# A change to a kernel

A Trainium2 kernel in raw Bass for eight cores. Each change is traced through the code before it is run; then its result is given, and at the end why.

## The inputs

From the reference program:

~~~python
D_MODEL = 1024
BATCH = 1
SEQ = 512
DEPTH = 1
N_META = 16
N_HEADS = 16
N_KV_HEADS = 4
HEAD_DIM = 64
Q_GROUP = N_HEADS // N_KV_HEADS
WINDOW = 128
BLOCK = 128
SSM_WIDTH = D_MODEL // 2
SSM_GROUP_CH = 16
SSM_GROUPS = SSM_WIDTH // SSM_GROUP_CH
SSM_STATE = 64
N_DIR = 2
DT_MIN = 1e-3
DT_MAX = 1e-1
D_FF = 2816
EPS = 1e-6
NEG = -1e30
ATTN_Q = N_HEADS * HEAD_DIM
ATTN_KV = N_KV_HEADS * HEAD_DIM
SPLITS = [ATTN_Q, ATTN_Q + ATTN_KV, ATTN_Q + 2 * ATTN_KV,
          ATTN_Q + 2 * ATTN_KV + SSM_WIDTH,
          ATTN_Q + 2 * ATTN_KV + SSM_WIDTH + D_MODEL]
IN_COLS = ATTN_Q + 2 * ATTN_KV + SSM_WIDTH + 2 * D_MODEL
kernel_name = "hybrid_s5_swa_macaron_encoder"
~~~

The reference program's inputs, by name, type and shape, before any split over the cores:

~~~text
x: float32 [1, 512, 1024]
meta_tokens: float32 [16, 1024]
ffn1_norm: float32 [1, 1024]
ffn1_w_gate: float32 [1, 1024, 2816]
ffn1_w_up: float32 [1, 1024, 2816]
ffn1_w_down: float32 [1, 2816, 1024]
mix_norm: float32 [1, 1024]
w_in: float32 [1, 1024, 4096]
ssm_lam_re: float32 [1, 2, 32, 64]
ssm_lam_im: float32 [1, 2, 32, 64]
ssm_log_dt: float32 [1, 2, 32]
ssm_b_re: float32 [1, 2, 32, 64, 16]
ssm_b_im: float32 [1, 2, 32, 64, 16]
ssm_c_re: float32 [1, 2, 32, 16, 64]
ssm_c_im: float32 [1, 2, 32, 16, 64]
ssm_d: float32 [1, 512]
ssm_w_glu: float32 [1, 512, 512]
attn_sink: float32 [1, 16]
w_branch_ssm: float32 [1, 512, 1024]
w_branch_attn: float32 [1, 1024, 1024]
w_out: float32 [1, 1024, 1024]
ffn2_norm: float32 [1, 1024]
ffn2_w_gate: float32 [1, 1024, 2816]
ffn2_w_up: float32 [1, 1024, 2816]
ffn2_w_down: float32 [1, 2816, 1024]
final_norm: float32 [1024]
~~~

## The kernel

This version passes the check below. Parts that the changes do not touch are left out, as marked.

~~~python
import math
from contextlib import ExitStack
import numpy as np
import concourse.bass as bass
from concourse import mybir
F32 = mybir.dt.float32
F32R = mybir.dt.float32r
ALU = mybir.AluOpType
ACT = mybir.ActivationFunctionType
AX = mybir.AxisListType
CORES = 8
P = 128
# ... lines 13 to 15 left out
T = META + SEQ
# ... lines 17 to 25 left out
HALVES = [slice(0, KD // 2), slice(KD // 2, KD)]
# ... lines 27 to 33 left out
GROUPS, STATE, CH = 32, 64, 16
SSM = GROUPS * CH
KS = SSM // P
GB = P // CH
CHUNK = 8
NCH = T // CHUNK
OCH = OWN // CHUNK
# ... lines 41 to 82 left out
LAGS = 2 * CHUNK - 1
# ... lines 84 to 89 left out
MADE = [*range(1, KS), 0]
# ... lines 91 to 107 left out
    slot, before, last = [], [], {}
# ... lines 109 to 113 left out
        before.append(last.get(n, OPENED[n] if n in (S_HI, S_HI + 1, S_X) else None))
# ... lines 115 to 133 left out
def build(nc, tokens, key_distance, ssm_mask, ffn1_norm, ffn1_w_gate, ffn1_w_up, ffn1_w_down, mix_norm, w_in,
# ... lines 135 to 137 left out
    with ExitStack() as ctx:
        def sb(name, shape, dt=F32, stack=ctx):
            return stack.enter_context(nc.sbuf_tensor(name, shape, dt))
# ... lines 141 to 163 left out
        k_odd = probs_area[:, 0:LAGS * 4 * CH].rearrange("p (l q c) -> p l q c", l=LAGS, q=4)
# ... lines 165 to 175 left out
        own_group = sb("own_group", [P, GB, CH])
# ... lines 177 to 200 left out
        kern = sb("kern", [P, 2, GB, CHUNK, CH], stack=made)
        with ExitStack() as s1:
# ... lines 203 to 206 left out
            lags = sb("lags", [P, KS, LAGS, CH], stack=s1)
            cT = sb("cT", [P, KS, 2, P], stack=s1)
            cpw = sb("cpw", [P, 2, GROUPS, CHUNK], stack=s1)
            t1 = sb("t1", [P, 2, T], stack=s1)
            t2 = sb("t2", [P, 2, T], stack=s1)
            bb = sb("bb", [P, 3, GB, CH], stack=s1)
            bb_pair = sb("bb_pair", [P, 2, GB, 2, CH], stack=s1)
# ... lines 214 to 220 left out
        bpw = prm[:, 0:2 * CHUNK].rearrange("p r g -> p (r g)").rearrange("p (q g k) -> p q g k", q=2, g=GROUPS)
        bpw_made = tmp[:].rearrange("p q k -> p (q k)")[:, 0:2 * GROUPS * CHUNK]
# ... lines 223 to 226 left out
        with ExitStack() as s2:
            w1b = [w1[:]]
            W = kern[:].rearrange("p q g s c -> p (q g s c)").rearrange("p (n g t k) -> p n g t k", n=4, g=GB, t=CHUNK)
            scan_tmp = sb("scan_tmp", [P, 4, GB, NCH], stack=s2)
            ta, tb = scan_tmp[:, 0:2], scan_tmp[:, 2:4]
            uT = scan_tmp[:].rearrange("p q g k -> p (q g k)").rearrange("p (b s k) -> p b s k", b=KS, s=CHUNK)
            U = sb("U", [P, GROUPS, NCH], stack=s2)
            w1b.append(sb("w1b", [P, 2, GB, P], stack=s2)[:])
            q_area = sb("q_area", [P, LAGS * 4 * CH + 9 * GB // 2 * CH], stack=s2)
            ev_q = q_area[:, 0:2 * 512].rearrange("p (b n) -> p b n", b=2)
            k_even = q_area[:, 0:LAGS * 4 * CH].rearrange("p (l q c) -> p l q c", l=LAGS, q=4)
            c_pair = q_area[:, LAGS * 4 * CH:].rearrange("p (n j q c) -> p n j q c", n=3, j=GB // 2, q=3)
            uo = sb("uo", [P, KS, CHUNK, OCH], stack=s2)
# ... lines 240 to 278 left out
        u_dram = nc.dram_tensor("u_regroup", [KS, GB, CH, CHUNK, NCH], F32, kind="Internal").ap()
# ... lines 280 to 296 left out
        u_mm, u_ready, k_mm, k_ready, v_ready = (sem(n) for n in ("u_mm", "u_ready", "k_mm", "k_ready", "v_ready"))
        u_out, u_in = ([sem(f"{n}{i}") for i in (0, 1)] for n in ("u_out", "u_in"))
# ... lines 299 to 314 left out
        F, B = slice(0, STATE), slice(STATE, P)
        def tile(t):
            return slice(t * P, min((t + 1) * P, T))
# ... lines 318 to 372 left out
        def _(sp):
# ... lines 374 to 397 left out
            for half in (0, 1):
                cols = slice(half * D // 2, (half + 1) * D // 2)
# ... lines 400 to 455 left out
        def _(pool):
# ... lines 457 to 494 left out
            step(pool.affine_select(out=own_group[:], in_=own_group[:], compare_op=ALU.is_ge, fill=0.0, base=0,
                                    pattern=[[-CH, GB], [0, CH]], channel_multiplier=1))
            step(pool.affine_select(out=own_group[:], in_=own_group[:], compare_op=ALU.is_ge, fill=0.0, base=CH - 1,
                                    pattern=[[CH, GB], [0, CH]], channel_multiplier=-1))
# ... lines 499 to 544 left out
            ts(tn(M0), tn(A_), 0.35, ALU.is_le)
            ts(tn(M1), tn(A_), -0.35, ALU.is_ge)
            tt(tn(M0), tn(M0), tn(M1), ALU.mult)
            ts(tn(M1), tn(M0), -1.0, ALU.mult, 1.0, ALU.add)
            pool.wait_ge(act_small_done, 2)
            ts(tn(EXPA), tn(EXPA), 1.0, ALU.subtract)
            tt(tn(EXPA), tn(EXPA), tn(M1), ALU.mult)
            tt(tn(E1), tn(E1), tn(M0), ALU.mult)
            tt(tn(E1), tn(E1), tn(EXPA), ALU.add)
            tt(tn(COSM1), tn(SINH), tn(SINH), ALU.mult)
            ts(tn(COSM1), tn(COSM1), -2.0, ALU.mult)
            ts(tn(COS), tn(COSM1), 1.0, ALU.add)
            ts(tn(ER), tn(E1), 1.0, ALU.add)
            tt(tn(LBR), tn(ER), tn(COS), ALU.mult)
            tt(tn(LBI), tn(ER), tn(SINR), ALU.mult)
            tt(tn(X_), tn(E1), tn(COS), ALU.mult)
            tt(tn(X_), tn(X_), tn(COSM1), ALU.add)
            tt(tn(DEN), tn(LR), tn(LR), ALU.mult)
            tt(tn(M0), tn(LI), tn(LI), ALU.mult)
            tt(tn(DEN), tn(DEN), tn(M0), ALU.add)
            tt(tn(CR), tn(X_), tn(LR), ALU.mult)
            tt(tn(M0), tn(LBI), tn(LI), ALU.mult)
            tt(tn(CR), tn(CR), tn(M0), ALU.add)
            tt(tn(CI), tn(LBI), tn(LR), ALU.mult)
            tt(tn(M0), tn(X_), tn(LI), ALU.mult)
            tt(tn(CI), tn(CI), tn(M0), ALU.subtract)
            tt(tn(R8), tn(ER), tn(ER), ALU.mult)
            tt(tn(R8), tn(R8), tn(R8), ALU.mult)
            tt(tn(R8), tn(R8), tn(R8), ALU.mult)
            powers(PW, tn(LBR), tn(LBI))
            u1, u2, tmp2 = [tn(COS), tn(SINR)], [tn(X_), tn(U2I)], [tn(M0), tn(M1)]
            cmul(u2, u1, u1, tmp2)
            cmul(u1, u2, u2, tmp2)
            cmul(u2, u1, u1, tmp2)
            powers(UB, u2[0], u2[1])
            powers(UA, tn(UB + 8), tn(UB + 17))
            pool.sem_inc(powers_ready, 1)
            for i in range(KS):
                if i + 1 < KS:
                    pool.wait_ge(ct_mm, i + 1)
                    pool.wait_ge(bb_ready, i + 1)
                    state_params(i + 1)
                pool.wait_ge(phase_ready, i + 1)
                pool.dma_start(phase_dram[MADE[i]], sums[:]).then_inc(phase_kept, 16)
                if i < KS - 1:
                    pool.wait_ge(w1_ev, 2 * i + 2)
                    pool.dma_start(w1_dram[MADE[i]], w1_row).then_inc(w1_kept, 16)
            def spread_decay(i):
                par = i % 2
                after(pool, sx_ready, i - 1)
                step(pool.tensor_copy(decay[:, par],
                                      prm[:, R8, i * GB:(i + 1) * GB].unsqueeze(2).to_broadcast([P, GB, NCH])))
                pool.memset(decay[:, par, :, 0:1], 0.0).then_inc(decay_ready, 1)
            def input_kernel_in(i):
                after(pool, sin_mm, 2 * i - 2)
                pool.dma_start(w1b[i % 2].rearrange("p q g n -> p (q g n)"), w1_dram[i]).then_inc(w1_in[i % 2], 16)
            def phases_in(i):
                after(pool, sx_ready, i - 1)
                pool.dma_start(eb[:, i % 2].rearrange("p q g k -> p (q g k)"), phase_dram[i]).then_inc(phase_in[i % 2], 16)
            def lag_blocks(i):
                after(pool, y_mm, i - 1)
                pool.tensor_tensor((k_even, k_odd)[i % 2],
                                   lags[:, MADE.index(i)].unsqueeze(2).to_broadcast([P, LAGS, 4, CH]),
                                   group_pick[:].unsqueeze(1).unsqueeze(3).to_broadcast([P, LAGS, 4, CH]), ALU.mult)
            def pair_c(i):
                after(pool, y_mm, i)
                for n in (0, 1):
                    pool.tensor_copy(c_pair[:, n, :, 0::2, :],
                                     cT[:, MADE.index(i), n].rearrange("p (j q c) -> p j q c", j=GB // 2, q=2))
                pool.tensor_scalar(c_pair[:, 2, :, 0::2, :],
                                   cT[:, MADE.index(i), 1].rearrange("p (j q c) -> p j q c", j=GB // 2, q=2),
                                   -1.0, None, ALU.mult).then_inc(c_paired, 1)
            token_rstd(1)
            pool.wait_ge(chunk_done, C_U)
            all_kept(pool)
            phases_in(0)
            input_kernel_in(1)
            phases_in(1)
            spread_decay(0)
            spread_decay(1)
# ... lines 625 to 630 stand in the diff
            lag_blocks(0)
            pair_c(0)
            input_kernel_in(3)
            phases_in(2)
            spread_decay(2)
            pool.wait_ge(chunk_done, C_V + 1)
            lag_blocks(1)
            phases_in(3)
            spread_decay(3)
            pair_c(1)
            lag_blocks(2)
            pair_c(2)
            lag_blocks(3)
            pair_c(3)
            for s in own:
                pool.wait_ge(s["var_ready"], 1)
                pool.tensor_tensor(rstd_o[:], var_o[:], expo[:], ALU.pow).then_inc(s["rstd_ready"], 1)
        @block.tensor
        def _(pe):
            def chunk_ready(c):
                if in_parts(c):
                    pe.wait_ge(w_hi, part_of(c) + 2)
                    pe.wait_ge(w_lo, part_of(c) + 2)
                else:
                    pe.wait_ge(w_loaded[SLOT[c]], LOAD * FILLS[c])
            def half_of(k):
                return slice(k % 2 * OWN, (k % 2 + 1) * OWN)
            def stand(bank, c, t0, nk, x_hi, x_lo, ready=None, from_k=0, beside=None, every=1):
                for k in range(nk):
                    if ready is not None:
                        pe.wait_ge(ready, from_k + k + 1)
                    cols = slice((t0 + every * k) * P, (t0 + every * k + 1) * P)
                    for n, (w, xt) in enumerate(((hi(c), x_hi), (hi(c), x_lo), (left(c), x_hi))):
                        for a in (0, 1):
                            ins = pe.matmul(PS[:, bank + a, 0:HALF], w[:, cols],
                                            xt[:, k, a * HALF:(a + 1) * HALF],
                                            start=k == 0 and n == 0, stop=k == nk - 1 and n == 2)
                        if beside is not None and 3 * k + n < 3 * nk - 1:
                            beside(3 * k + n)
                return ins
            def stream(bank, c, x, nk, first, last):
                for k in range(nk):
                    ins = pe.matmul(PS[half_of(k), bank, :], x(k), raw(c)[:, k * 512:(k + 1) * 512],
                                    start=first and k < 2, stop=last and k >= nk - 2)
                return ins
            def wide(banks, c, x, k0, width=D, to=0):
                for n, bank in enumerate(banks):
                    cols = slice(n * 512, min((n + 1) * 512, width))
                    o = to if cols.stop - cols.start < 512 else 0
                    for k in (0, 1):
                        ins = pe.matmul(PS[half_of(k), bank, o:o + cols.stop - cols.start], x(2 * k0 + k),
                                        raw(c)[:, k * width + cols.start:k * width + cols.stop], start=k0 == 0, stop=k0 == 3)
                return ins
            def turn(b):
                pe.wait_ge(ev_ready, b + 1)
                for j in range(4):
                    o = TR_COL[b] + j * OWN
                    for h in (0, 1):
                        cols = slice((2 * j + h) * OWN, (2 * j + h + 1) * OWN)
                        ins = pe.matmul(PS[half_of(h), TR_BANK[b], o:o + OWN], (ev_q if b < B_GATE else ev)[:, b % 2, cols], fold[:], start=True, stop=True)
                ins.then_inc(tr_mm, 1)
            def sum_squares(n):
                s = norms[n]
                pe.wait_ge(s["sum_ready"], KD + 1)
                for t in range(FULL + 1):
                    cols = tile(t)
                    ins = pe.matmul(PS[0:cols.stop - cols.start, ssq_bank(n), t:t + 1], ssum[:, cols], ones[:, 0:1],
                                    start=True, stop=True)
                ins.then_inc(s["ssq_mm"], 1)
            def spread_rstd(n):
                s = norms[n]
                pe.wait_ge(s["diag_ready"], 1)
                for t in range(FULL):
                    pe.matmul(PS[:, 6, tile(t)], ones[:], diag[:, t, :], start=True, stop=True)
                pe.matmul(PS[:, 7, 0:REST], ones[0:REST, :], diag[0:REST, FULL, 0:REST], start=True, stop=True
                          ).then_inc(s["bcast_mm"], 1)
            def ssm_evacuated(c):
                for i, stage in ssm_slots(c):
                    if stage == 0:
                        pe.wait_ge(ct_ev, i + 1)
# ... lines 711 to 730 left out
            def ssm_lags(c, h):
                banks = ssm_banks(c)
                for i, stage in ssm_slots(c):
# ... lines 734 to 737 left out
                    for ri in (0, 1):
                        for j in range(GB // 2):
                            for dr, part in enumerate((B, F)):
                                pe.matmul(PS[2 * CH * j:2 * CH * (j + 1), banks[dr], 0:P],
# ... lines 742 to 845 left out
            def value_tile(t):
                bank, o = value_at(t)
                back = slice(T - WINDOW, T)
# ... lines 849 to 866 left out
            def ssm_input(i):
                par = i % 2
                after(pe, w1_in[par], 16 * ((i + 1) // 2))
                pe.wait_ge(u_in[i // 2], 16 * CHUNK)
                after(pe, sin_ev, 6 * i)
                for ri, bank in ((0, 6), (1, 0)):
                    for g in range(GB):
                        for part in (F, B):
                            ins = pe.matmul(PS[part, bank + g // 4, (g % 4) * NCH:(g % 4 + 1) * NCH],
                                            w1b[par][:, ri, g, part], U[:, i * GB + g, :], start=True, stop=True)
                    ins.then_inc(sin_mm, 1)
            def ssm_output(i):
# ... lines 879 to 882 left out
                for lag in (0, *range(1 - CHUNK, 0), *range(1, CHUNK)):
                    n, t0, s0 = CHUNK - abs(lag), max(lag, 0), max(-lag, 0)
                    for h in (0, 1):
                        part = slice(h * OWN, (h + 1) * OWN)
                        pe.matmul(PS[part, 4, i * OWN + t0 * OCH:i * OWN + (t0 + n) * OCH],
                                  (k_even, k_odd)[i % 2][part, lag + CHUNK - 1].rearrange("p q c -> p (q c)"),
                                  uo[part, i, s0:s0 + n, :].rearrange("p s k -> p (s k)"), start=lag == 0, stop=False)
                pe.wait_ge(ahead_ready, i + 1)
                for m in (0, 1):
                    for n, c in enumerate((0, 0, 1, 2)):
                        for j in range(GB // 2):
                            ins = pe.matmul(PS[2 * CH * j:2 * CH * (j + 1), 4, i * OWN:(i + 1) * OWN],
# ... lines 895 to 898 left out
            def scores(t):
# ... lines 900 to 903 left out
                for n in range(3):
                    for b in (0, 1):
                        part = slice(b * DH, (b + 1) * DH)
# ... lines 907 to 916 left out
            def values(t):
# ... lines 918 to 921 left out
                dims = slice((2 * a + b) * DH, (2 * a + b + 1) * DH)
                for j in range(KTILES):
                    for r in (0, 1):
                        own = slice(r * OWN, (r + 1) * OWN)
# ... lines 926 to 1068 left out
        def _(act):
# ... lines 1070 to 1098 left out
            def ssm_kernels(c, stages):
                banks = ssm_banks(c)
                for i, stage in ssm_slots(c):
# ... lines 1102 to 1113 left out
                    if stage == 6:
# ... lines 1115 to 1117 left out
                        for dr, dst, src in ((0, 0, CH), (1, 8 * CH, 0)):
                            act.activation(lags[:, i].rearrange("p l c -> p (l c)")[:, dst:dst + 7 * CH], PS[:, banks[dr], src:src + 7 * CH], ACT.Copy
                                           ).then_inc(krow_ev, 1)
            def late_constants():
                with nc.allow_non_contiguous_dma("gains and parameters, a few KB"):
                    for n, g in enumerate((mix_norm[0], ffn2_norm[0], final_norm)):
                        act.dma_start(gains[:, n + 1, :], g.rearrange("(k p) -> p k", p=P)).then_inc(const_loaded, 16)
                    act.wait_ge(consts_made, 1)
                    act.dma_start(dskip[:], ssm_d[0].rearrange("(b p) -> p b", p=P)).then_inc(const_loaded, 16)
                    for b in (0, 1):
                        act.dma_start(negsink[b * OWN:(b + 1) * OWN, :],
                                      attn_sink.rearrange("o (t b) -> b o t", b=2)[b].to_broadcast([OWN, TILES])
                                      ).then_inc(const_loaded, 16)
                act.dma_start(mask[:], ssm_mask).then_inc(const_loaded, 16)
            def up_step(f):
                c, b = c_up(f), f % 2
                if f > 1:
                    split_hi(c + 1)
                if f == 0:
                    act.wait_ge(lam_tr, 1)
                    act.activation(prm[:, LR:LI + 1].rearrange("p q g -> p (q g)"), PS[:, 5, 0:2 * GROUPS], ACT.Copy)
                    act.activation(tn(DT), PS[:, 5, 2 * GROUPS:3 * GROUPS], ACT.Exp).then_inc(act_small_done, 1)
                    late_constants()
                    split_hi(c + 2)
                    rstd_out(0)
                ssm_kernels(c, (0,))
                act.wait_ge(gate_scaled, f + 1)
                act.activation(t1[:, b], t1[:, b], ACT.Silu).then_inc(silu_done, 1)
                ssm_kernels(c, (4, 6))
                act.wait_ge(gg_ready, f + 1)
                if f == FH:
                    act.wait_ge(chunk_done, c_down(0, KD - 1) + 1)
                act.activation(gh[:, f % FH, :], t2[:, b], ACT.Copy).then_inc(gh_ready, 1)
            def down_step(half, m):
                c = c_down(half, m)
                split_hi(c + 1)
                ssm_kernels(c, (0, 4, 6))
                if half == 1:
                    norm_hi(1, m, down_added, KD + m + 1)
                    norm_square(1, m)
            with nc.allow_non_contiguous_dma("gains and parameters, a few KB"):
                act.dma_start(gains[:, 0, :], ffn1_norm[0].rearrange("(k p) -> p k", p=P)).then_inc(gain_loaded, 16)
                for q, lam in enumerate((ssm_lam_re, ssm_lam_im)):
                    act.dma_start(lam_raw[:, q], lam[0].rearrange("d g p -> g d p")).then_inc(lam_loaded, 16)
                act.dma_start(dt_raw, ssm_log_dt[0].rearrange("d g -> g d")).then_inc(lam_loaded, 16)
            act.wait_ge(consts_made, 1)
            act.activation(first_copy[:], expo[:], ACT.Copy)
            act.wait_ge(gain_loaded, 16)
            for k in range(KD):
                if k == KD - 1:
                    act.wait_ge(w_loaded[SLOT[0]], LOAD)
                    act.activation(hi(0)[:, KD * P:CW], raw(0)[:, KD * P:CW], ACT.Copy).then_inc(w_hi, 1)
                if k % 2:
                    act.wait_ge(x_tr, k + 1)
                    act.wait_ge(x_even, k // 4 * 2 + 1)
                    act.activation(hT[:, k, 0:FULL * P], PS[:, x_bank(k), :], ACT.Copy).then_inc(x_odd, 1)
                    norm_hi(0, k, x_odd, k // 2 + 1)
                else:
                    norm_hi(0, k, x_even, k // 2 + 1)
                if k == 3:
                    act.wait_ge(half_loaded, 16)
                    act.activation(hi(0)[:, 0:KD * P], raw(0)[:, 0:KD * P], ACT.Copy).then_inc(w_hi, 1)
                    norm_square(0, 0)
                    norm_square(0, 1)
                if k == 5:
                    norm_square(0, 2)
            norm_square(0, 3)
            split_hi(1)
            for k in range(KD // 2, KD):
                norm_square(0, k)
            for half in (0, 1):
                for f in range(half * FH, (half + 1) * FH):
                    up_step(f)
                    if f == 1:
                        act.wait_ge(const_loaded, 112)
                        act.wait_ge(act_small, 1)
                        act.activation(tn(EXPA), tn(A_), ACT.Exp)
                        act.activation(tn(SINH), tn(RH), ACT.Sin)
                        act.activation(tn(SINR), tn(R_), ACT.Sin).then_inc(act_small_done, 1)
                for m in range(KD):
                    down_step(half, m)
            def regroup_out(i):
# ... lines 1200 to 1217 stand in the diff
            all_kept(act)
# ... lines 1219 to 1225 stand in the diff
                    act.wait_ge(sin_mm, 2 * i + ri + 1)
                    def src(part):
                        return PS[part, bank:bank + 2, 0:4 * NCH].rearrange("p a (g k) -> p a g k", g=4)
                    def dst(part, cols):
                        return sin_[part, i % 2, ri, :, cols].rearrange("p (a g) k -> p a g k", a=2)
                    act.activation(dst(F, slice(0, NCH - OCH)), src(F)[:, :, :, OCH:NCH], ACT.Copy).then_inc(sin_ev, 1)
                    act.activation(dst(F, slice(NCH - OCH, NCH)), src(F)[:, :, :, 0:OCH], ACT.Copy).then_inc(sin_ev, 1)
                    act.activation(dst(B, slice(None, None, -1)), src(B), ACT.Copy).then_inc(sin_ev, 1)
            def queries(a):
                act.wait_ge(tr_mm, a + 1)
                act.activation(qT[:, a].rearrange("p r n -> p (r n)"), PS[:, TR_BANK[a], 0:QG * OWN], ACT.Copy,
                               scale=DH ** -0.5).then_inc(q_ready, 1)
            def gates_out(n):
                act.wait_ge(tr_mm, B_GATE + n + 1)
                act.activation(gsig[:, 4 * n:4 * (n + 1), :].rearrange("p m n -> p (m n)"),
                               PS[:, TR_BANK[B_GATE + n], 0:4 * OWN], ACT.Copy).then_inc(gates_ev, 1)
            def y_out():
                act.wait_ge(y_mm, KS)
                act.activation(y1, PS[:, 4, 0:KS * OWN], ACT.Copy).then_inc(y_ev, 1)
            def exps(t):
                act.wait_ge(negm_ready, t + 1)
                row = sc[:, t % 3, :]
                act.activation(row, row, ACT.Exp, bias=negm[:, t:t + 1], accum_out=rs[:, t:t + 1])
                act.activation(sk[:, t:t + 1], sk[:, t:t + 1], ACT.Exp).then_inc(exp_done, 1)
            def values_out():
                act.wait_ge(rk_mm, 1)
                act.wait_ge(chunk_done, C_V + 1)
                act.activation(rcol[:, FULL + 1:FULL + 3], PS[:, 5, 256:258], ACT.Copy).then_inc(rk_ready, 1)
                act.wait_ge(rk_ready, 1)
                for t in range(KTILES):
                    bank, o = value_at(t)
                    ins = act.activation(vt[:, t, :], PS[:, bank, o:o + KVH * DH], ACT.Copy, scale=value_rstd(t))
                ins.then_inc(v_ready, 1)
            queries(0)
            queries(1)
            state_inputs(0)
            state_inputs(1)
            values_out()
            state_inputs(2)
            evacuate(B_GATE)
            evacuate(B_GATE + 1)
            state_inputs(3)
            gates_out(0)
            gates_out(1)
            exps(0)
            y_out()
            for t in range(TILES):
                if t + 1 < TILES:
                    exps(t + 1)
                if t == 2:
                    evacuate(B_GATE + 2)
                    evacuate(B_GATE + 3)
                if t in (3, 4):
                    gates_out(t - 1)
                act.wait_ge(t_mm, t + 1)
                after(act, pv_mm, t - 1)
                act.activation(pt[:, t % 2].rearrange("p j n -> p (j n)"), PS[:, 7, 0:KEYS], ACT.Copy).then_inc(pt_act, 1)
                if t == 1:
                    act.wait_ge(gelu_arg, 1)
                    act.activation(arg[:], arg[:], ACT.Exp, scale=-GELU_SCALE).then_inc(gelu_exp, 1)
                if t == TILES - 1:
                    evacuate(B_GLU)
            act.wait_ge(pv_mm, TILES)
            act.activation(yas[:], PS[:, 4, :].rearrange("p (m n) -> p m n", m=KD), ACT.Copy).then_inc(yas_ready, 1)
            act.wait_ge(tr_mm, B_GLU + 1)
            act.activation(sig[:].rearrange("p b n -> p (b n)"), PS[:, 5, KS * OWN:2 * KS * OWN], ACT.Sigmoid).then_inc(glu_sig, 1)
            act.activation(gsig, gsig, ACT.Sigmoid).then_inc(gates_sig, 1)
            for b in (B_BA, B_BA + 1, B_BS, B_BS + 1, B_OUT, B_OUT + 1):
                evacuate(b)
            for p in range(PAIRS):
                act.wait_ge(tr_mm, gate_block(p) + 1)
                after(act, gg2, p - 1)
                gate = slice(0, 4 * OWN if p < PAIRS - 1 else 2 * OWN)
                act.activation(f1[:, p % 2, gate], PS[:, TR_BANK[gate_block(p)], gate], ACT.Silu).then_inc(silu2, 1)
            for n in (0, 1):
                evacuate(B_DOWN2 + n)
        @block.vector
        def _(ve):
            link = Chain(ve, dve_chain)
            def as_f32(ap):
# ... lines 1306 to 1347 left out
            big = [P, GB // 2, CHUNK, CH]
            def table(k):
                return [prm[:, k + 9 * q:k + 9 * q + 9] for q in (0, 1)]
            def ssm_setup():
# ... lines 1352 to 1359 left out
                for q in (0, 1):
                    for dst, part, order in ((cpw, F, slice(1, 9)), (cpw, B, slice(8, 0, -1)),
                                             (by_state, F, slice(7, None, -1)), (by_state, B, slice(0, 8))):
# ... lines 1363 to 1365 left out
            halves = [slice(h * GB // 2, (h + 1) * GB // 2) for h in (0, 1)]
            t4 = [tmp[:, q, 0:GB * P // 2].rearrange("p (g s c) -> p g s c", g=GB // 2, s=CHUNK) for q in (0, 1)]
            def b_bar(i):
                gs = slice(MADE[i] * GB, (MADE[i] + 1) * GB)
                ve.wait_ge(ssm_in, i * 128 + 128)
                after(ve, lag_mm, i)
                coef = [prm[:, k, gs].unsqueeze(2).to_broadcast([P, GB, CH]) for k in (CR, CI)]
# ... lines 1373 to 1379 left out
            def own_lag0(i):
# ... lines 1381 to 1385 left out
                ve.tensor_reduce(lags[:, i, CHUNK - 1, :], own.rearrange("p (g c) -> p c g", g=GB), AX.X, ALU.add
                                 ).then_inc(lag0_ready, 1)
                ve.wait_ge(lag0_ready, i + 1)
            def phases(i):
                gs = slice(MADE[i] * GB, (MADE[i] + 1) * GB)
# ... lines 1391 to 1393 left out
                cmul([phase[:, q].rearrange("p g (j l) -> p g j l", l=8) for q in (0, 1)],
                     [ua[q][:, :, gs].rearrange("p j g -> p g j").unsqueeze(3).to_broadcast(es) for q in (0, 1)],
                     [ub[q][:, 0:8, gs].rearrange("p l g -> p g l").unsqueeze(2).to_broadcast(es) for q in (0, 1)],
# ... lines 1397 to 1401 left out
            def groups(i, h):
                return slice(MADE[i] * GB + halves[h].start, MADE[i] * GB + halves[h].stop)
# ... lines 1404 to 1471 left out
                                        ).then_inc(down_added, 1)
                if half == 1:
                    norm_step(1, m)
                ssm_late(c)
            norm_start(0)
            ve.memset(var[:], 1.0)
            for k in range(KD):
                if k % 2 == 0:
                    ve.wait_ge(x_tr, k + 1)
                    if k % (KD // 2) == 0:
                        kk = slice(k, k + KD // 2)
                        ve.tensor_copy(hT[:, kk, FULL * P:T],
                                       PS[:, 0, k * REST:(k + KD // 2) * REST].rearrange("p (k n) -> p k n", n=REST))
                    ve.tensor_copy(hT[:, k, 0:FULL * P], PS[:, x_bank(k), :]).then_inc(x_even, 1)
                if k == 0:
                    ve.wait_ge(gain_loaded, 16)
                if k:
                    norm_step(0, k - 1)
                if k == 4:
                    ve.wait_ge(w_hi, 1)
                    ve.tensor_tensor(left(0)[:, 0:KD * P], raw(0)[:, 0:KD * P], as_f32(hi(0)[:, 0:KD * P]), ALU.subtract
                                     ).then_inc(w_lo, 1)
            norm_step(0, KD - 1)
            ve.wait_ge(w_hi, 2)
            ve.tensor_tensor(left(0)[:, KD * P:CW], raw(0)[:, KD * P:CW], as_f32(hi(0)[:, KD * P:CW]), ALU.subtract
                             ).then_inc(w_lo, 1)
            for half in (0, 1):
                for f in range(half * FH, (half + 1) * FH):
                    up_step(f)
                if half == 1:
                    ve.wait_ge(phase_kept, 16 * KS)
                    norm_start(1)
                for m in range(KD):
                    down_step(half, m)
            ve.tensor_copy(h_own[:], hT[:, :, 0:OWN])
            split_lo(C_U + 1)
            token_var(1)
            token_diag(1)
            ve.wait_ge(norms[1]["rstd_ready"], 1)
            ve.wait_ge(norms[1]["xh_ready"], KD)
            all_kept(ve)
            def u_tile(bt):
                for h in (0, 1):
                    ins = ve.tensor_tensor(
                        uT[:, bt, :, h * (NCH // 2):(h + 1) * (NCH // 2)].rearrange("p s k -> p k s"),
                        PS[:, 2 * bt + h, 0:HALF].rearrange("p (k s) -> p k s", s=CHUNK),
                        rstd_b[:, h * HALF:(h + 1) * HALF].rearrange("p (k s) -> p k s", s=CHUNK), ALU.mult)
                ins.then_inc(u_ready, 1)
            tt(xo[:], h_own[:], rstd_b[:, 0:OWN].unsqueeze(1).to_broadcast([P, KD, OWN]), ALU.mult)
            ve.tensor_tensor(xo[:], xo[:], gains[:, 1, :].unsqueeze(2).to_broadcast([P, KD, OWN]), ALU.mult
                             ).then_inc(xo_ready, 1)
            ve.wait_ge(u_mm, 1)
            u_tile(0)
            ve.wait_ge(chunk_done, C_U + 1)
            u_tile(1)
            split_lo(C_K)
            for dst, src in zip(xk, (xh, xl)):
                ve.tensor_copy(dst[:, :, 0:OWN], src[:, :, P:AHEAD])
                blocks = src[:, :, AHEAD:AHEAD + BLOCKS * OWN].rearrange("p k (b n) -> p k b n", n=OWN)[:, :, :, 0:META]
                ve.tensor_copy(dst[:, :, OWN:P].rearrange("p k (b n) -> p k b n", n=META), blocks)
            ve.tensor_copy(rk[:, 0:OWN], rstd_b[0:1, P:AHEAD])
            ve.tensor_copy(rk[:, OWN:P].rearrange("p (b n) -> p b n", n=META), key_pieces(rstd_b[0:1])[1]
                           ).then_inc(xk_ready, 1)
            ve.wait_ge(u_mm, 2)
            u_tile(2)
            ve.wait_ge(chunk_done, C_U + 2)
            u_tile(3)
            split_lo(C_V)
            def key_half(a):
                if a:
                    ve.wait_ge(chunk_done, C_K + 1)
                else:
                    ve.wait_ge(k_mm, 1)
                ve.tensor_tensor(in_halves(kT[:, a]), pair_of(2 * a), in_halves(rstd_b[:]), ALU.mult
                                 ).then_inc(k_ready, 1)
            key_half(0)
            def scan(i):
                par = i % 2
                ve.wait_ge(sin_ev, 6 * (i + 1))
                ve.wait_ge(phase_in[par], 16 * (i // 2 + 1))
                ve.wait_ge(decay_ready, i + 1)
                if i == 0:
                    ve.wait_ge(uo_ready, 1)
                e = [eb[:, par, q, :, 0:NCH] for q in (0, 1)]
                states = sin_[:, par]
                cmul([ta[:, 0], tb[:, 0]], e, [states[:, 0], states[:, 1]], [ta[:, 1], tb[:, 1]], conj=True)
                for q, t in ((0, ta), (1, tb)):
                    link(ve.tensor_tensor_scan(states[:, q].rearrange("p g k -> p (g k)"),
                                               decay[:, par].rearrange("p g k -> p (g k)"),
                                               t[:, 0].rearrange("p g k -> p (g k)"), 0.0, ALU.mult, ALU.add))
                used = slice(NCH - OCH - 1, NCH - 1)
                for q, r, n, m in ((0, 0, 0, 0), (1, 1, 0, 1), (0, 1, 1, 0), (1, 0, 1, 1)):
                    ins = ve.tensor_tensor(tu[:, n, m], e[q][:, :, used], states[:, r, :, used], ALU.mult)
                link(ins)
                for part, src in ((F, slice(0, OCH)), (B, slice(None, None, -1))):
                    ve.tensor_tensor(sx[part, par, 0], tu[part, 0, 0, :, src], tu[part, 0, 1, :, src], ALU.subtract)
                    ins = ve.scalar_tensor_tensor(out=sx[part, par, 1], in0=tu[part, 1, 0, :, src], scalar=-1.0,
                                                  in1=tu[part, 1, 1, :, src], op0=ALU.mult, op1=ALU.subtract)
                ins.then_inc(sx_ready, 1)
            def states_ahead(i):
                par = i % 2
                ve.wait_ge(sx_ready, i + 1)
                if i == 0:
                    ve.wait_ge(chunk_done, C_V + 1)
                after(ve, y_mm, i)
                power = [cpw[:, q, i * GB:(i + 1) * GB].unsqueeze(3).to_broadcast([P, GB, CHUNK, OCH]) for q in (0, 1)]
                state = [sx[:, par, r].unsqueeze(2).to_broadcast([P, GB, CHUNK, OCH]) for r in (0, 1)]
                for n, (q, r) in enumerate(((0, 0), (1, 1), (0, 1), (1, 0))):
                    ins = ve.tensor_tensor(W[:, n], power[q], state[r], ALU.mult)
                ins.then_inc(ahead_ready, 1)
            scan(0)
            key_half(1)
            for i in range(1, KS):
                scan(i)
                states_ahead(i - 1)
            states_ahead(KS - 1)
            ve.wait_ge(dist_in, 96)
            link(ve.tensor_scalar(negsink[:], negsink[:], -1.0, None, ALU.mult))
            def maxima(t):
                ve.wait_ge(s_mm, 2 + t // 4 * 4 + t % 2 * 2)
                after(ve, t_mm, t - 2)
                link(ve.scalar_tensor_tensor(out=sc[:, t % 3], in0=dist, scalar=negslope[:, t:t + 1],
                                             in1=PS[:, score_bank(t), 0:KEYS], op0=ALU.mult, op1=ALU.add))
                ve.sem_inc(biased, 1)
                link(ve.tensor_reduce(mx[:, t:t + 1], sc[:, t % 3], AX.X, ALU.max))
                link(ve.scalar_tensor_tensor(out=negm[:, t:t + 1], in0=mx[:, t:t + 1], scalar=-1.0,
                                             in1=negsink[:, t:t + 1], op0=ALU.mult, op1=ALU.min))
                ve.tensor_tensor(sk[:, t:t + 1], negm[:, t:t + 1], negsink[:, t:t + 1], ALU.subtract
                                 ).then_inc(negm_ready, 1)
            def normalised(t):
                ve.wait_ge(exp_done, t + 1)
                tt(den[:, t:t + 1], rs[:, t:t + 1], sk[:, t:t + 1], ALU.add)
                link(ve.reciprocal(den[:, t:t + 1], den[:, t:t + 1]))
                ve.tensor_scalar(sc[:, t % 3], sc[:, t % 3], den[:, t:t + 1], None, ALU.mult).then_inc(p_ready, 1)
            def by_time(t):
                return t.rearrange("p b (k t) -> p b t k", t=CHUNK)
            maxima(0)
            maxima(1)
            for t in range(TILES):
                normalised(t)
                if t + 2 < TILES:
                    maxima(t + 2)
                if t == 1:
                    ve.wait_ge(y_ev, 1)
                    tt(arg[:], y1, y1, ALU.mult)
                    link(ve.scalar_tensor_tensor(out=arg[:], in0=arg[:], scalar=1.0 / GELU_CUBIC, in1=y1, op0=ALU.add,
                                                 op1=ALU.mult))
                    ve.tensor_scalar(arg[:], arg[:], -EXP_RANGE / GELU_SCALE, None, ALU.max).then_inc(gelu_arg, 1)
                if t == 2:
                    ve.wait_ge(gelu_exp, 1)
                    ts(arg[:], arg[:], 1.0, ALU.add)
                    link(ve.reciprocal(arg[:], arg[:]))
                    ve.tensor_tensor(z[:], y1, arg[:], ALU.mult).then_inc(z_ready, 1)
            ve.wait_ge(glu_sig, 1)
            ve.tensor_tensor(by_time(ysf[:]), z[:].rearrange("p (b t k) -> p b t k", b=KS, t=CHUNK), sig[:].rearrange("p b (t k) -> p b t k", t=CHUNK), ALU.mult
                             ).then_inc(ysf_ready, 1)
            for h in (0, 1):
                ve.wait_ge(tr_mm, B_BS + h + 1)
                ve.wait_ge(gates_sig, 1)
                link(ve.tensor_tensor(mg[:, h], gsig.rearrange("p (b m) n -> p b m n", b=2)[:, :, HALVES[h], :],
                                      PS[:, 6 + h, :].rearrange("p (b m n) -> p b m n", b=2, m=KD // 2), ALU.mult))
                ve.tensor_tensor(mg[:, h, 0], mg[:, h, 0], mg[:, h, 1], ALU.add).then_inc(mg_ready, 1)
            def own_gained(n, part):
                return ve.tensor_tensor(xn[:, part], h_own[:, part],
                                        gains[:, n + 2, part].unsqueeze(2).to_broadcast([P, part.stop - part.start, OWN]),
                                        ALU.mult)
# ... lines 1638 to 1649 left out
            def gate_up(p):
                n = 4 if p < PAIRS - 1 else 2
                up = slice(0, 4 * OWN) if p < PAIRS - 1 else slice(2 * OWN, 4 * OWN)
# ... lines 1653 to 1691 left out
def scan_mask(core):
    first = META + OWN * core
    later = first + CHUNK * np.arange(OCH, NCH) < T
    rows = np.ones((2, NCH), np.float32)
    rows[0, 0:NCH - OCH] = ~later
    rows[1, 0:NCH - OCH] = later[::-1]
# ... lines 1698 to 1706 left out
    for core in range(CORES):
# ... lines 1708 to 1719 left out
~~~

## The check

Each version is built for the chip and then run in the instruction-level simulator with its race detector on. The run must end, and the outputs must be finite and agree with the reference within bounds. A version can fail by a data race, a semaphore race, a deadlock, NaN or inf, wrong values, a read of memory that it has not written, or a refusal by the build. The simulator fills memory that was never written with NaN and refuses most reads of bytes that still belong to an earlier tile.

## Change 1, to the kernel above

~~~diff
--- before.py
+++ after.py
@@ -625,6 +625,10 @@
             step(pool.tensor_tensor(group_pick[:], own_group[:, 0:4, 0], own_group[:, 4:8, 0], ALU.add))
             pool.wait_ge(u_ready, KS)
             pool.tensor_copy(uo[:], uT[:, :, :, 0:OCH]).then_inc(uo_ready, 1)
+            pool.wait_ge(u_out[1], 32)
+            for s in range(CHUNK):
+                pool.dma_start(U[s * CH:(s + 1) * CH, 2 * GB:4 * GB, :],
+                               u_dram.rearrange("b g c s k -> s c (b g) k")[s][:, 2 * GB:4 * GB, :]).then_inc(u_in[1], 16)
             input_kernel_in(2)
             pool.wait_ge(tr_mm, B_Q + 2)
             step(pool.memset(c_pair, 0.0))
@@ -1200,18 +1204,18 @@
                 act.wait_ge(u_ready, i + 1)
                 act.dma_start(u_dram[i].rearrange("g c s k -> (g c) (s k)"),
                               uT[:, i].rearrange("p s k -> p (s k)")).then_inc(u_out[i // 2], 16)
-            def regroup_in(later):
-                gs = slice(later * 2 * GB, (later + 1) * 2 * GB)
-                act.wait_ge(u_out[later], 32)
+            def regroup_in():
+                gs = slice(0, 2 * GB)
+                act.wait_ge(u_out[0], 32)
                 for s in range(CHUNK):
                     act.dma_start(U[s * CH:(s + 1) * CH, gs, :],
-                                  u_dram.rearrange("b g c s k -> s c (b g) k")[s][:, gs, :]).then_inc(u_in[later], 16)
+                                  u_dram.rearrange("b g c s k -> s c (b g) k")[s][:, gs, :]).then_inc(u_in[0], 16)
             split_hi(C_U + 1)
             rstd_out(1)
             regroup_out(0)
             split_hi(C_K)
             regroup_out(1)
-            regroup_in(0)
+            regroup_in()
             regroup_out(2)
             split_hi(C_V)
             regroup_out(3)
@@ -1219,7 +1223,6 @@
             act.wait_ge(xo_ready, 1)
             evacuate(B_Q)
             evacuate(B_Q + 1)
-            regroup_in(1)
             def state_inputs(i):
                 after(act, sx_ready, i - 1)
                 for ri, bank in ((0, 6), (1, 0)):
~~~

### Trace

Step 1. The hunks in order.
- Hunk 1 (pool): after the `uo` copy and before `input_kernel_in(2)`, it adds `pool.wait_ge(u_out[1], 32)` and eight DMAs. They go from `u_dram` into `U[s*CH:(s+1)*CH, 2*GB:4*GB, :]`, each incrementing `u_in[1]` by 16.
- Hunk 2 (act): `regroup_in(later)` becomes `regroup_in()`, fixed to groups 0..15, `u_out[0]` and `u_in[0]`. The call `regroup_in(0)` becomes `regroup_in()`.
- Hunk 3 (act): `regroup_in(1)` after `evacuate(B_Q + 1)` is removed. With it goes act's wait `u_out[1] >= 32`.

Step 2. Shapes of the added DMAs. T = 16 + 512 = 528, NCH = 66, CHUNK = 8, CH = 16, GB = 8. `gs` for later = 1 was slice(16, 32), and `2 * GB:4 * GB` is 16:32. For s = 0 the destination is partitions 0..15, for s = 4 it is 64..79, for s = 7 it is 112..127. The source `[s][:, 16:32, :]` is [16, 16, 66]. Both sides are F32, so there is no cast, and partitions are walked by dim 0 only. A plain DRAM to SBUF copy may be issued from GpSimd. The operands are legal.

Step 3. Do the counts on `u_in[1]` and `u_out[1]` still add up? Eight DMAs at 16 give 128. `ssm_input(2)` and `ssm_input(3)` wait `pe.wait_ge(u_in[i // 2], 16 * CHUNK)`, which is 128, so all eight must have landed. `u_out[i // 2]` receives 16 from `regroup_out(2)` and 16 from `regroup_out(3)`, total 32. A wait for the full 32 cannot be met by partial completions. For half 0, `regroup_in()` waits 32 on `u_out[0]` and gives 128 on `u_in[0]`, unchanged. The counts agree.

Step 4. Can pool block for ever? Its new wait needs `regroup_out(3)`, which needs `u_ready` 4 from `u_tile(3)` on the vector engine. Pool already waited `u_ready >= KS` just above, so that is met. Among the printed lines before `regroup_out(3)`, act waits `u_ready`, `u_out[0]` and the bodies of `split_hi` and `rstd_out(1)`; `token_rstd(1)`, which serves the latter, was issued by pool earlier. Next, `input_kernel_in(2)` waits `sin_mm` 2, from PE's `ssm_input(0)`, which needs `u_in[0]` and not `u_in[1]`. `ssm_input(2)` needs `u_in[1]`, issued before that point. No cycle appears in the printed lines.

Step 5. Is U free when pool writes it? Pool has passed `all_kept(pool)`, `chunk_done` for C_U and `u_ready` 4. Act already writes groups 0..15 of U at an earlier place, before `all_kept(act)`. The body of `all_kept` is left out, yet pool has called it as act had. The new destination is disjoint from groups 0..15, which PE reads in `ssm_input(0)` and `ssm_input(1)`. Nothing printed shows an unordered owner of those bytes.

Step 6. What else did the removed wait protect? `regroup_out(i)` reads `uT[:, i]` by DMA, and `uT` is a view of `scan_tmp`. Per partition, `scan_tmp` is 4 * 8 * 66 = 2112 words and `uT` is 4 * 8 * 66 = 2112 words. Each block i of `uT` has 8 * 66 = 528 words, as does each `scan_tmp[:, i]`. Hence `uT[:, 2]` is exactly `scan_tmp[:, 2]` = `tb[:, 0]`, and `uT[:, 3]` is `scan_tmp[:, 3]` = `tb[:, 1]`.
The overwriting instruction is in `scan(0)`: `cmul([ta[:, 0], tb[:, 0]], e, [states[:, 0], states[:, 1]], [ta[:, 1], tb[:, 1]], conj=True)`. Its outputs and temporaries cover all four blocks.

Step 7. Which waits stand before that write now?
- `sin_ev >= 6`: from act's `state_inputs(0)`, 2 banks by 3 activations.
- `phase_in[0] >= 16`: from `phases_in(0)`, issued by pool before the new wait.
- `decay_ready >= 1`: from `spread_decay(0)`, also before it.
- `uo_ready >= 1`: from `pool.tensor_copy(uo[:], ...)`, the instruction directly before `pool.wait_ge(u_out[1], 32)`. It orders pool's own read of `uT` only.

Previously act ran `regroup_in(1)`, with its `u_out[1] >= 32`, before `state_inputs(0)`. Thus `sin_ev` 6 implied that both DMA reads of blocks 2 and 3 had completed. Act now goes from `evacuate(B_Q + 1)` through `queries(0)` and `queries(1)` to `state_inputs(0)` with no such wait.

Step 8. Does another chain supply the order? `state_inputs(0)` waits `sin_mm` 1 and 2. PE's `ssm_input(0)` waits `u_in[0]` 128, and `u_in[0]` follows `u_out[0] >= 32` alone. That covers blocks 0 and 1 of `uT`, so writes to `ta` are safe. Blocks 2 and 3 have only `u_out[1]`, now waited on solely by pool. The first increments pool makes after that wait are `u_in[1]`, used by `ssm_input(2)`, and `w1_in[0]` from `input_kernel_in(2)`, whose second count (16 * ((2 + 1) // 2) = 16) is first wanted at i = 2. Neither precedes `scan(0)`.
Act having issued `regroup_out(3)` before `state_inputs(0)` proves nothing about completion. The Trainium skill's page "DMA: Bandwidth & Descriptors" says that the completion semaphore is the ordering an author has. `queries` and the tr_mm waits come from PE and the evacuations; the bodies of `evacuate` and SP's lines are left out, but no printed line there mentions `u_out[1]`.

Step 9. Trip i = 1 and later. `scan(1)` waits `sin_ev` 12, which needs `ssm_input(1)` and again only `u_in[0]`. `scan(2)` needs `sin_ev` 18, so `ssm_input(2)` and `u_in[1]`, which follows the wait. The gap thus covers scans 0 and 1, first met at the `cmul` of `scan(0)`.

Step 10. Would the gap harm values? In time, the DMAs of `regroup_out(2)` and `regroup_out(3)` probably finish well before `scan(0)`, after the query evacuations and the state matmuls, so the numbers could stay right. The missing order does not depend on that luck: a DMA read of `uT[:, 2:4]` and a vector write of `tb` share bytes with nothing between them.

Step 11. Weighing. The counts, operands, U destination and progress all close on the printed lines. The one fault is the lost happens-before edge from `u_out[1]` through act and `sin_ev` to `scan(0)`. The race detector is expected to report the write of `tb` against the outbound DMA read of `uT`. The forecast is a data race, with wrong values less likely and later. The remaining doubt is an unseen wait in the omitted lines.

Verdict before the run: it fails with a data race (chance of passing: 8 in 100).

### Result

The version failed with a data race.

~~~text
RaceCondition: Single-core race (core 0)
WRITE(scan_tmp) without proper synchronization with prior op READ(scan_tmp) that updates u_out1 to 16, but this WRITE only waited on u_out1 >= 0. The prior op is SDMA packets on HWDGE queue of Activation (qActDynamicHW) engines 0,1,2,3,4,5,6,7,8,9,10,11,12,13,14,15 (#21 on engine 0).
Prior Instruction I-6273 : ACT DMACopy wait:S[u_ready]>=3 out=[dt.float32@u_regroup_set+135168:[[528, 128], [1, 528]]] in=[dt.float32@scan_tmp_set+1056:[[2112, 128], [1, 528]]] queue=qActDynamicHW mode=Copy oob_is_err=True cce_op=AluOpType.bypass single_packet=False ant_dge_precooked=True  update:S[u_out1]+=16
Current Instruction I-7205 : DVE TensorTensor out=[dt.float32@scan_tmp_set+1056:[[2112, 128], [1, 528]]] in=[dt.float32@eb_set:[[2304, 128], [72, 8], [1, 66]], dt.float32@sin__set+528:[[2112, 128], [1, 528]]] op=AluOpType.mult 
~~~

## Trying a fix

Steps 6 to 8 found this fault. The READ of scan_tmp+1056 is regroup_out(2), sending uT[:, 2] (u_regroup offset 135168 = 2 * 67584). The WRITE is scan(0)'s cmul into tb[:, 0]. Only u_out[1] at 32 covers blocks 2 and 3, so scan(0) must wait for it.

~~~diff
--- before.py
+++ after.py
@@ -1556,4 +1556,5 @@
                 if i == 0:
                     ve.wait_ge(uo_ready, 1)
+                    ve.wait_ge(u_out[1], 32)
                 e = [eb[:, par, q, :, 0:NCH] for q in (0, 1)]
                 states = sin_[:, par]
~~~

The full 32 orders both outbound reads, blocks 2 and 3, before the first write of scan_tmp, and program order on the vector engine covers later scans. Both u_out[1] increments need only u_tile(2) and u_tile(3), issued before scan(0), so no cycle is added. No count changes. The remaining risk is an unseen owner of U's upper half under the pool DMAs, hidden by the first race. Chance of passing: 88 in 100.

The patched version passed the check.

The run confirms the order on `scan_tmp`, and with it the simulator's progress and values; the patched version was not run on a chip. The patch cures the fault and keeps the move to pool. It gives up only overlap of `scan(0)` with the outbound reads. A wait on act before `state_inputs(0)` would also serve, but would hold act. The forecast's "need only `u_tile(2)` and `u_tile(3)`" is false: in act's order `regroup_out(3)` also follows `regroup_in()`, with its `u_out[0]` wait, and `split_hi(C_V)`.

## Why change 1 failed

The rule, from the Trainium skill's page "DMA: Bandwidth & Descriptors", is that a DMA's data is settled only at its full completion count, and issue order is no substitute. Before the change, `regroup_in(1)` on act waited for that count ahead of `state_inputs(0)`, so `scan(0)` inherited it through `sin_ev`. A chip has the same missing order: a late read would send scan products to `u_dram` and then into `U`.

The trace in hindsight. The verdict before the run was right. Step 6 with steps 7 and 8 decided it.

One detail is false. Step 8 calls the wait on `w1_in[0]` for block 2 its "second count". The printed calls are `input_kernel_in(1)`, `(2)` and `(3)`, so `input_kernel_in(2)` gives the first count, 16. The conclusion stands.

Step 4 rested on the unseen bodies of `split_hi` and `rstd_out`, step 5 on `all_kept`, and step 8 on `evacuate` and SP's lines. The failing result settles the doubt about an unseen wait on `u_out[1]`, and the pass of the patched version settles the simulator's progress and counts, and its view of `U`. Step 10's timing guess remains untested.

To carry over. When a wait leaves an engine, alone or with the work behind it, list what that engine signalled after the wait, and check whether any later access on another engine relied on those signals for the order that the wait gave. Here that access was a write of the buffer that the outbound DMAs read.
